# A change to a kernel

A Trainium2 kernel in raw Bass. Each change is traced through the code before it is run; then its result is given, and at the end why.

## The inputs

From the reference program:

~~~python
D_MODEL = 1024
BATCH = 1
SEQ = 256
DEPTH = 1
N_MIXERS = 2
MLSTM_HEADS = 4
MLSTM_DK = 128
MLSTM_DV = D_MODEL // MLSTM_HEADS
MLSTM_CHUNK = 128
QK_WIDTH = MLSTM_HEADS * MLSTM_DK
V_WIDTH = MLSTM_HEADS * MLSTM_DV
N_GATE_COLS = 4 * MLSTM_HEADS
MLSTM_IN_WIDTH = 2 * QK_WIDTH + 2 * V_WIDTH + N_GATE_COLS
FORGET_BIAS = 3.0
POOL_WINDOWS = (2, 4, 8, 16)
POOL_GROUPS = len(POOL_WINDOWS)
POOL_GROUP_WIDTH = D_MODEL // POOL_GROUPS
D_FF = 4 * D_MODEL
PLE_DIM = 256
N_MLSTM_LAYERS = (DEPTH + N_MIXERS - 1) // N_MIXERS
N_POOL_LAYERS = DEPTH // N_MIXERS
EPS = 1e-6
CHUNK = 64
Q_BLOCK = 128
FOX_HEADS = 8
FOX_HEAD_DIM = 64
FOX_WIDTH = FOX_HEADS * FOX_HEAD_DIM
RWKV_HEADS = 8
RWKV_HEAD_DIM = 64
RWKV_WIDTH = RWKV_HEADS * RWKV_HEAD_DIM
W_LORA = 64
A_LORA = 64
G_LORA = 128
GN_EPS = 64e-5
PEER_HEADS = 8
PEER_N_KEYS = 128
PEER_N_EXPERTS = PEER_N_KEYS * PEER_N_KEYS
PEER_HALF = 128
PEER_TOPK = 16
PEER_TOKEN_BLOCK = 128
DN_ALPHA = (2 * DEPTH) ** 0.25
LN_EPS = 1e-5
def setup_inputs(seed=0):
    out = dict(first_inputs(seed))
    for name, value in second_inputs(seed + 1).items():
        if name != "x":
            out[name + "_2"] = value
    return out
def setup_inputs(seed=0):
    import zlib
    import numpy as np
    out = dict(_drawn_inputs(seed))
    spreads = {}
    factors = {'norm_ple': 5.877,
     'ple_gate_b': 26.945,
     'fox_f_bias_2': 38.144,
     'rwkv_w2_2': 8.0,
     'rwkv_k_k_2': 37.732,
     'rwkv_k_a_2': 3.901,
     'rwkv_ln_g_2': 4.872,
     'rwkv_ln_b_2': 33.527,
     'ln1_b_2': 3.963,
     'ln2_b_2': 5.682}
    for name, (base, spread) in spreads.items():
        noise = np.random.default_rng([zlib.crc32(name.encode()), seed]).standard_normal(out[name].shape)
        drawn = base * np.exp(spread * noise) if base else spread * noise
        out[name] = __import__('jax').numpy.asarray(drawn.astype(out[name].dtype))
    for name, factor in factors.items():
        out[name] = (out[name] * factor).astype(out[name].dtype)
    return out
~~~

## The kernel

This version passes the check below. Parts that the changes do not touch are left out, as marked.

~~~python
from contextlib import ExitStack
import concourse.bass as bass
from concourse import mybir
ALU = mybir.AluOpType
ACT = mybir.ActivationFunctionType
F32 = mybir.dt.float32
F32R = mybir.dt.float32r
BF16 = mybir.dt.bfloat16
U32 = mybir.dt.uint32
AX_X = mybir.AxisListType.X
P = 128
S = 256
NT = S // P
# ... lines 14 to 20 left out
FH, FD = 8, 64
# ... lines 22 to 29 left out
PH, NK, TOPK = 8, 128, 16
LISTS = 2 * PH
COUNTS = [
    ("qk", 8), ("v", 8), ("o", 8), ("mix_out", 8), ("w1", 32), ("w2", 32), ("ple_gate", 8), ("ple", 2),
    ("rwkv", RW_CHUNKS), ("fox_qk", 8), ("fox_v", 4), ("gates", 16), ("p_fox", 4), ("p_rwkv", 4), ("w_o", 8),
    ("peer_q", 16), ("keys", 2), ("u", NK), ("v_table", NK),
]
FIRST = {}
_at = 0
for _name, _n in COUNTS:
    FIRST[_name] = _at
    _at += _n
N_ITEMS = _at
RING = 4
# ... lines 44 to 65 left out
def bass_blocks(nc, weights, x_in, p_in, vec_in, rows_in, gate_w_in, lora_in, mb_in, fb_in, out):
    with ExitStack() as ctx:
        base = 16512
        slab = ctx.enter_context(nc.sbuf_tensor("slab", [P, 53208], F32))
        def at(name, shape, dt, offset):
            return nc.alloc_sbuf_tensor_at(name, shape, dt, offset=base + offset)
        H = at("H", [P, NT, D], F32, 0)
        XH = at("XH", [P, KC, S], F32R, 8192)
        XL = at("XL", [P, KC, S], F32R, 16384)
        RAW = at("RAW", [P, RING, D], F32, 24576)
# ... lines 76 to 92 stand in the diff
        A0 = 81664
        M0 = A0 + 114688
        mask_m = at("mask_m", [P, 2, 2, S], F32, M0)
        fpt = at("fpt", [P, 2, 384], F32, M0)
# ... lines 97 to 102 left out
        sel8 = at("sel8", [FH, FH, P], F32, M0 + 10496)
# ... lines 104 to 130 left out
        YFH = at("YFH", [P, 4, S], F32R, A0 + 24576)
        YFL = at("YFL", [P, 4, S], F32R, A0 + 28672)
        YRH = at("YRH", [P, 4, S], F32R, A0 + 32768)
        YRL = at("YRL", [P, 4, S], F32R, A0 + 36864)
# ... lines 135 to 141 stand in the diff
        CR = at("CR", [P, NPAIR, NCH, 2, CH_T], F32, A0 + 49152)
        PK = at("PK", [P, NCH, 2, NPAIR, P], F32, A0 + 57344)
        BKT = at("BKT", [P, NCH, NPAIR, P], F32, A0 + 73728)
        UV = at("UV", [P, NCH, NPAIR, P], F32, A0 + 81920)
# ... lines 146 to 150 left out
        GL = at("GL", [P, NPAIR, NCH], F32, C0 + 7328)
# ... lines 152 to 163 left out
        HS = at("HS", [P, NK, S], F32, A0)
# ... lines 165 to 167 left out
        SC = at("SC", [P, NT, LISTS, NK], F32, R0 + 32768)
# ... lines 169 to 175 left out
        bp = at("bp", [P, PH, TOPK], U32, R0 + 3584)
        bai = at("bai", [P, PH, TOPK], U32, R0 + 4096)
        bbi = at("bbi", [P, PH, TOPK], U32, R0 + 4608)
# ... lines 179 to 189 stand in the diff
        LB2 = at("LB2", [P, D], F32, 20480)
        PS = ctx.enter_context(nc.psum_tensor("PS", [P, 8, 512], F32))
        sems = {}
        def sem(name):
            if name not in sems:
                sems[name] = ctx.enter_context(nc.semaphore(name))
            return sems[name]
        w_landed = [sem(f"w_landed{i}") for i in range(RING)]
        w_hi, w_lo, w_used = sem("w_hi"), sem("w_lo"), sem("w_used")
# ... lines 199 to 204 left out
        def after(name, n=1):
# ... lines 206 to 209 left out
        def _(sp):
            sp.dma_start(H[:, :, :], x_in.rearrange("(t p) d -> p t d", p=P)).then_inc(sem("x_landed"), 16)
            for n in range(RING):
                sp.dma_start(RAW[:, n, :], weights[n]).then_inc(w_landed[n], 16)
            full = (N_ITEMS // RING) * RING
            with sp.Fori(1, N_ITEMS // RING) as i:
                for slot in range(RING):
                    n = i * RING
                    sp.wait_ge(w_lo, n + (slot + 1 - RING))
                    sp.dma_start(RAW[:, slot, :], weights[bass.ds(n + slot, 1)].rearrange("a p d -> p (a d)")).then_inc(w_landed[slot], 16)
            for n in range(full, N_ITEMS):
                sp.wait_ge(w_lo, n + 1 - RING)
                sp.dma_start(RAW[:, n % RING, :], weights[n]).then_inc(w_landed[n % RING], 16)
# ... lines 223 to 227 left out
        def _(pool):
            made = sem("pool_made")
            count = [0]
            def link(ins):
                count[0] += 1
                ins.then_inc(made, 1)
                pool.wait_ge(made, count[0])
# ... lines 235 to 237 left out
            link(nc.gpsimd.memset(ident[:, :], 1.0))
            keep(ident[:, :], [[-1, P]], 0, 1, ALU.is_equal)
            nc.gpsimd.memset(ones_row[:, :], 1.0).then_inc(sem("ident_ready"), 1)
            link(nc.gpsimd.memset(sel4[:, :, :], 1.0))
            keep(sel4[:, :, :], [[-1, MH], [0, P]], 0, 1, ALU.is_equal)
            link(nc.gpsimd.memset(sel8[:, :, :], 1.0))
            keep(sel8[:, :, :], [[-1, FH], [0, P]], 0, 1, ALU.is_equal)
# ... lines 245 to 251 left out
            for half in range(2):
                v = mask_r[64 * half:64 * half + 64, :]
# ... lines 254 to 263 left out
            link(nc.gpsimd.iota(iota_f[:, :], [[1, P]], base=0, channel_multiplier=0,
# ... lines 265 to 270 left out
            full = (N_ITEMS // RING) * RING
# ... lines 272 to 277 left out
        def _(act):
            A = nc.scalar.activation
            feed_at = [0]
            def split_high(n, slot, used=None):
                act.wait_ge(w_landed[slot], landed_value(n))
                if used is not None:
                    act.wait_ge(w_used, used)
                nc.scalar.copy(WH[:, slot, :], RAW[:, slot, :]).then_inc(w_hi, 1)
# ... lines 286 to 292 left out
            def used(n):
                feed(n)
                act.wait_ge(w_used, n + 1)
# ... lines 296 to 302 left out
            def root(r, src, dst, msem):
                act.wait_ge(sem("ms_ready"), msem)
                A(dst, src, ACT.Sqrt).then_inc(sem("sq_ready"), 1)
            def sumsq(r, h_sem, h_val):
                act.wait_ge(sem(h_sem), h_val)
                for t in range(NT):
                    A(XS[:, t, :], H[:, t, :], ACT.Square, accum_out=ST[:, 2 * r + t:2 * r + t + 1]).then_inc(
                        sem("ss_ready"), 1)
            def evac_high(r, gain):
                for c in range(KC):
                    act.wait_ge(sem("tr_ready"), 4 * r + c // 2 + 1)
                    src = PS[:, 4 + c // 2, (c % 2) * S:(c % 2 + 1) * S]
                    A(XH[:, c, :], src, ACT.Copy, scale=col(gain, c) if gain else 1.0).then_inc(sem("xh_ready"), 1)
# ... lines 316 to 318 left out
            nc.scalar.copy(FWH[:, :, :], gw[:, :, 16:24]).then_inc(sem("gwh_ready"), 1)
# ... lines 320 to 325 left out
            A(GA[:, 2:4, :], f2, ACT.Abs).then_inc(sem("g_act"), 1)
            act.wait_ge(sem("g_act"), 1)
            A(GA[:, 2:4, :], GA[:, 2:4, :], ACT.Exp, scale=-1.0).then_inc(sem("g_act"), 1)
            act.wait_ge(sem("g_act"), 2)
            act.wait_ge(sem("consts_ready"), 1)
            A(GA[:, 2:4, :], GA[:, 2:4, :], ACT.Ln, bias=eps_c[0:MH, 0:1]).then_inc(sem("g_act"), 1)
            act.wait_ge(sem("m_ready"), 1)
            A(GA[:, 0:2, :], GA[:, 0:2, :], ACT.Exp, scale=-1.0).then_inc(sem("emt_ready"), 1)
# ... lines 334 to 338 left out
            for e in range(2 * MH):
                act.wait_ge(sem("w_ready"), e + 1)
                A(WE[:, e % 2], WE[:, e % 2], ACT.Exp, scale=-1.0).then_inc(sem("e_ready"), 1)
            act.wait_ge(sem("fin_done"), 2 * MH)
            for t in range(NT):
                for h in range(MH):
                    last = A(XS[:, t, h * MDV:(h + 1) * MDV], hacc[:, t, h * MDV:(h + 1) * MDV], ACT.Square,
                             accum_out=ST[:, 24 + 4 * t + h:25 + 4 * t + h])
# ... lines 347 to 353 left out
            def z_high(m):
                act.wait_ge(sem("zf_ready"), m + 1)
                nc.scalar.copy(ZH[:, m, :], ZF[:, m % 4, :]).then_inc(sem("zh_ready"), 1)
            for m in range(32):
# ... lines 358 to 360 left out
                A(RT[:, m % 4, :], PS[:, 4 + m % 4, 0:S], ACT.Relu).then_inc(sem("relu_ready"), 1)
# ... lines 362 to 369 left out
            nc.scalar.copy(PTH[:, :, :], PS[:, 0, :].rearrange("p (c s) -> p c s", c=2)).then_inc(sem("pth_ready"), 1)
# ... lines 371 to 380 left out
            for m in range(RW_CHUNKS):
# ... lines 382 to 384 left out
                nc.scalar.copy(Z[:, m, 1:S + 1], PS[:, 4 + m % 4, 0:S]).then_inc(sem("b2_out"), 1)
            for m in range(8):
                used(FIRST["fox_qk"] + m)
                nc.scalar.copy(fqk[:, m, :], PS[:, 4 + (RW_CHUNKS + m) % 4, 0:S]).then_inc(sem("b2_out"), 1)
# ... lines 389 to 391 left out
            A(LT[:, 1, :], SH[:, 13, :], ACT.Sigmoid).then_inc(sem("lt_ready"), 1)
            feed(FIRST["fox_v"] + 3)
            act.wait_ge(sem("fr_ready"), 1)
            A(fr[:, 1, :], fr[:, 0, :], ACT.Abs).then_inc(sem("f_act"), 1)
            act.wait_ge(sem("f_act"), 1)
            A(fr[:, 1, :], fr[:, 1, :], ACT.Exp, scale=-1.0).then_inc(sem("f_act"), 1)
            act.wait_ge(sem("f_act"), 2)
            A(fr[:, 1, :], fr[:, 1, :], ACT.Ln, bias=eps_c[0:FH, 0:1]).then_inc(sem("f_act"), 1)
# ... lines 400 to 407 left out
            nc.scalar.copy(GG[:, :, :].rearrange("p c s -> p (c s)"), PS[:, 0:2, :].rearrange("p b n -> p (b n)")).then_inc(
# ... lines 409 to 412 left out
            A(T[1][:, :, :], T[5][:, :, :], ACT.Exp, scale=DECAY)
            A(T[2][:, :, :], T[2][:, :, :], ACT.Exp, scale=-DECAY).then_inc(sem("gdec_ready"), 1)
            def gate_out(g):
                used(FIRST["gates"] + 4 * g + 3)
                for t in range(NT):
                    last = A(SG[:, t, g * 512:(g + 1) * 512], PS[:, 2 * ((g + 1) % 2) + t, :], ACT.Sigmoid)
# ... lines 419 to 424 left out
            def f_exp(h):
                act.wait_ge(sem("fmax_ready"), h + 1)
                s0 = 64 + 8 * (h % 2)
                A(fp[:, h % 2, 0:P], fp[:, h % 2, 0:P], ACT.Exp, bias=ST[:, s0 + 2:s0 + 3], scale=FD ** -0.5,
                  accum_out=ST[:, s0 + 4:s0 + 5])
                A(fp[:, h % 2, P:384], fp[:, h % 2, P:384], ACT.Exp, bias=ST[:, s0 + 3:s0 + 4], scale=FD ** -0.5,
                  accum_out=ST[:, s0 + 5:s0 + 6]).then_inc(sem("fexp_ready"), 1)
            def f_pt(h):
# ... lines 433 to 435 left out
                nc.scalar.copy(fpt[:, h % 2, :], PS[:, 6 + h % 2, 0:384]).then_inc(sem("fpt_ready"), 1)
            for h in range(FH + 1):
                if h < FH:
# ... lines 439 to 441 left out
            act.wait_ge(sem("fo_mm"), FH)
            nc.scalar.copy(YFH[:, :, :].rearrange("p c s -> p (c s)"), PS[:, 0:2, :].rearrange("p b n -> p (b n)")).then_inc(
                sem("yfh_ready"), 1)
            act.wait_ge(sem("bkt_mm"), 1)
            nc.scalar.copy(BKT[:, :, :, :].rearrange("p c q n -> p (c q n)"),
                           PS[:, 0:4, :].rearrange("p b n -> p (b n)")).then_inc(sem("bkt_ready"), 1)
            act.wait_ge(sem("uv_mm"), 1)
            nc.scalar.copy(UV[:, :, :, :].rearrange("p c q n -> p (c q n)"),
                           PS[:, 4:8, :].rearrange("p b n -> p (b n)")).then_inc(sem("uv_ready"), 1)
            for half in range(2):
                for k, (_, _, dst, adds, _) in enumerate(INVERSE):
                    if adds:
                        continue
                    act.wait_ge(sem("inv_mm"), half * len(INVERSE) + k + 1)
                    b = 2 * (k % 4)
                    nc.scalar.copy(inv[dst][:, :, :].rearrange("p u n -> p (u n)"),
                                   PS[0:64, b:b + 2, :].rearrange("p b n -> p (b n)")).then_inc(sem("inv_copied"), 1)
            for c in range(NCH):
                act.wait_ge(sem("u_mm"), c + 1)
                nc.scalar.copy(UV[0:64, c, :, :].rearrange("p q n -> p (q n)"), PS[0:64, 1, :]).then_inc(sem("u_ready"), 1)
                act.wait_ge(sem("y_mm"), c + 1)
                nc.scalar.copy(YT[:, :, c * CH_T:(c + 1) * CH_T],
# ... lines 464 to 466 left out
            nc.scalar.copy(YRH[:, :, :], YC[:, :, :]).then_inc(sem("yrh_ready"), 1)
            feed(FIRST["p_rwkv"] + 3)
            act.wait_ge(w_used, FIRST["p_rwkv"])
# ... lines 470 to 473 left out
            def layer_norm(k, h_val, ms_val):
                act.wait_ge(sem("h_ready"), h_val)
                for t in range(NT):
                    A(XS[:, t, :], H[:, t, :], ACT.Copy, accum_out=ST[:, 80 + 2 * k + t:81 + 2 * k + t]).then_inc(
                        sem("sum_ready"), 1)
                for t in range(NT):
                    act.wait_ge(sem("xc_ready"), 2 * k + t + 1)
                    A(XS[:, t, :], H[:, t, :], ACT.Square, accum_out=ST[:, 88 + 2 * k + t:89 + 2 * k + t]).then_inc(
                        sem("var_ready"), 1)
                root(0, ST[:, 96 + 2 * k:98 + 2 * k], ST[:, 96 + 2 * k:98 + 2 * k], ms_val)
            layer_norm(0, 5, 8)
            evac_high(T_X2, None)
            for m in range(LISTS):
                used(FIRST["peer_q"] + m)
                nc.scalar.copy(QH[:, m, :], PS[:, 4 + m % 4, 0:S]).then_inc(sem("qh_ready"), 1)
            used(FIRST["keys"] + 1)
            for t in range(NT):
                nc.scalar.copy(SC[:, t, :, :].rearrange("p l k -> p (l k)"),
                               PS[:, 4 * t:4 * t + 4, :].rearrange("p b n -> p (b n)")).then_inc(sem("u_bank_free"), 1)
            U0 = FIRST["u"]
            feed(U0 - 1 + 1)
# ... lines 495 to 502 stand in the diff
                        n = 4 * i + RING + c
                        split_high_dyn(U0, n, c)
                    u_evac(i, half, False)
            def split_high_dyn(first, rel, c):
                slot = (first + c) % RING
                act.wait_ge(w_landed[slot], 16 * ((first + c) // RING + 1) + 4 * (rel - c))
                act.wait_ge(w_used, rel + (first + 1 - RING))
                nc.scalar.copy(WH[:, slot, :], RAW[:, slot, :]).then_inc(w_hi, 1)
            with act.Fori(0, NK // 8) as i:
                u_body(i)
            act.wait_ge(sem("bv_ready"), 1)
            A(be[:, :, :, :], be[:, :, :, :], ACT.Exp).then_inc(sem("bexp_ready"), 1)
            act.wait_ge(sem("ijg_ready"), 1)
            act.wait_ge(sem("ijg_mm"), 1)
            nc.scalar.copy(IT[:, :], PS[:, 2, 0:S])
            nc.scalar.copy(JT[:, :], PS[:, 2, S:2 * S])
            nc.scalar.copy(GT[:, :], PS[:, 3, 0:S]).then_inc(sem("ijgT_ready"), 1)
# ... lines 520 to 557 stand in the diff
            layer_norm(1, 7, 9)
        @block.tensor
        def _(pe):
            mm = nc.tensor.matmul
            tp = nc.tensor.transpose
            def transposes(r, src, name, value):
                if value is not None:
                    pe.wait_ge(sem(name), value)
                for c in range(KC):
                    for t in range(NT):
                        last = tp(PS[:, 4 + c // 2, (c % 2) * S + t * P:(c % 2) * S + (t + 1) * P],
                                  src[:, t, c * P:(c + 1) * P], ident[:, :])
                    if c % 2:
                        last.then_inc(sem("tr_ready"), 1)
            def split(pairs, dst, start, stop):
                for k, (a, b) in enumerate(pairs):
                    last = mm(dst, a, b, start=start and k == 0, stop=stop and k == len(pairs) - 1)
                return last
            def form_a(first, groups, per_group, xh, xl, bank=lambda g: 2 * (g % 2), free=None, seed=None, ready=None):
                n = first
                for g in range(groups):
# ... lines 579 to 582 left out
                    for i in range(per_group):
# ... lines 584 to 586 left out
                        for kk in range(2):
                            k = 2 * i + kk
                            wh = WH[:, n % RING, kk * 512:(kk + 1) * 512]
                            wl = WL[:, n % RING, kk * 512:(kk + 1) * 512]
# ... lines 591 to 594 left out
                        last.then_inc(w_used, 1)
                        n += 1
            def form_b(first, count, place, free):
                for m in range(count):
                    n = first + m
                    free(m)
                    pe.wait_ge(w_lo, n + 1)
                    for k in range(KC):
                        wh, wl = WH[:, n % RING, k * P:(k + 1) * P], WL[:, n % RING, k * P:(k + 1) * P]
                        last = split([(wh, XH[:, k, :]), (wh, XL[:, k, :]), (wl, XH[:, k, :])], place(m),
                                     k == 0, k == KC - 1)
                    last.then_inc(w_used, 1)
            def wait(name, value):
                if value > 0:
                    pe.wait_ge(sem(name), value)
# ... lines 610 to 622 left out
            for c in range(4):
                for t in range(NT):
                    last = tp(PS[0:MH, 1 + c // 2, (c % 2) * S + t * P:(c % 2) * S + (t + 1) * P],
                              gtok[:, t, 4 * c:4 * c + 4], ident[:, :])
# ... lines 627 to 790 left out
            for c in range(NCH):
                for q in range(NPAIR):
                    last = tp(PS[:, 4 + c, q * P:(q + 1) * P], BK[:, q, c, :, :].rearrange("p a t -> p (a t)"),
                              ident[:, :])
            last.then_inc(sem("uv_mm"), 1)
            wait("uv_ready", 1)
            for half in range(2):
                wait("inv_in", half + 1)
                adds0 = half * evacuated(len(INVERSE) - 1, True)
                copies0 = half * evacuated(len(INVERSE) - 1, False)
                for k, (a, b, dst, adds, need) in enumerate(INVERSE):
# ... lines 802 to 804 left out
                    X = MINV[:, 2 * half:2 * half + 2, :, :].rearrange("p c u n -> p (c u) n")
                    bank = 2 * (k % 4)
                    for u in range(16):
                        dst = PS[0:64, bank + u // 8, (u % 8) * 64:(u % 8 + 1) * 64]
                        left = X[:, u, :] if a == "X" else inv[a][:, u, :]
                        if b == "I":
                            last = tp(dst, left, ident[0:64, 0:64])
                        else:
                            last = mm(dst, left, X[:, u, :] if b == "X" else inv[b][:, u, :], start=True, stop=True)
                    last.then_inc(sem("inv_mm"), 1)
            wait("inv_added", 2 * evacuated(len(INVERSE) - 1, True))
            for c in range(NCH):
                wait("s_ready", c)
                for q in range(NPAIR):
                    if c:
                        mm(PS[0:64, 0, q * P:(q + 1) * P], CR[:, q, c, 0, :], S2[:, q, :], start=True, stop=True)
                    for h2 in range(2):
                        last = mm(PS[0:64, 0, q * P + 64 * h2:q * P + 64 * h2 + 64], PK[:, c, h2, q, 0:64],
# ... lines 823 to 826 left out
                for q in range(NPAIR):
                    for h2 in range(2):
                        k = q * P + 64 * h2
                        last = mm(PS[0:64, 1, k:k + 64], MINV[:, c, h2 * NPAIR + q, :], ZS[:, k:k + 64], start=True,
# ... lines 831 to 833 left out
                for q in range(NPAIR):
                    last = mm(PS[:, 3, q * P:(q + 1) * P], BKT[:, c, q, :], UV[:, c, q, :], start=True, stop=True)
                last.then_inc(sem("su_mm"), 1)
                wait("yt_ready", c)
                for q in range(NPAIR):
                    if c:
                        mm(PS[:, 2, q * 64:(q + 1) * 64], S2[:, q, :], CR[:, q, c, 1, :], start=True, stop=True)
                    for h2 in range(2):
                        last = mm(PS[64 * h2:64 * h2 + 64, 2, q * 64:(q + 1) * 64], UV[:, c, q, 64 * h2:64 * h2 + 64],
# ... lines 843 to 846 left out
            for b in range(2):
                last = mm(PS[:, 4 + b, :], blk_ones[:, :], YT[:, 2 * b:2 * b + 2, :], start=True, stop=True)
            last.then_inc(sem("gn_mm"), 1)
            wait("ysq_ready", 1)
            for b in range(2):
                last = mm(PS[:, 6 + b, :], blk_ones[:, :], T[0][:, 2 * b:2 * b + 2, :], start=True, stop=True)
# ... lines 853 to 863 left out
            for i in range(2):
                n = FIRST["keys"] + i
                pe.wait_ge(w_lo, n + 1)
                for j in range(LISTS // 2):
                    l = i * (LISTS // 2) + j
                    wh, wl = WH[:, n % RING, j * NK:(j + 1) * NK], WL[:, n % RING, j * NK:(j + 1) * NK]
                    for t in range(NT):
                        h, lo = QH[:, l, t * P:(t + 1) * P], QL[:, l, t * P:(t + 1) * P]
                        last = split([(h, wh), (h, wl), (lo, wh)], PS[:, 4 * t + l // 4, (l % 4) * NK:(l % 4 + 1) * NK],
# ... lines 873 to 879 stand in the diff
                        pe.wait_ge(sem("u_bank_free"), 2 * i + (c // 2 + 1))
                    pe.wait_ge(w_lo, 4 * i + (U0 + c + 1))
                    for k in range(KC):
                        wh, wl = WH[:, slot, k * P:(k + 1) * P], WL[:, slot, k * P:(k + 1) * P]
# ... lines 884 to 889 stand in the diff
            for a in range(3):
                for t in range(NT):
                    k = a * S + t * P
# ... lines 893 to 942 stand in the diff
                pe.wait_ge(w_lo, j + (V0 + 1))
                pe.wait_ge(sem("cl_ready"), j + 1)
                for t in range(NT):
                    h, l = CH[:, c, t * P:(t + 1) * P], CL[:, c, t * P:(t + 1) * P]
                    for half in range(2):
                        wh = WH[:, slot, half * 512:(half + 1) * 512]
# ... lines 949 to 958 stand in the diff
                v_item(NK - 4 + c, c, stop=(c == 3))
        @block.vector
        def _(dve):
# ... lines 962 to 964 left out
            def link(ins):
                steps[0] += 1
                ins.then_inc(step, 1)
                dve.wait_ge(step, steps[0])
            def wait(name, value):
                if value > 0:
                    dve.wait_ge(sem(name), value)
            def used(n):
                dve.wait_ge(w_used, n + 1)
            def mean_eps(dst, src, scale, eps):
                V.tensor_scalar(dst, src, scale, eps, ALU.mult, ALU.add).then_inc(sem("ms_ready"), 1)
            def normed(r, ss_val, root_val):
                wait("ss_ready", ss_val)
                rs = ST[:, 16 + 2 * r:18 + 2 * r]
                mean_eps(rs, ST[:, 2 * r:2 * r + 2], 1.0 / D, EPS)
# ... lines 980 to 986 left out
                                           ALU.subtract).then_inc(sem("xl_ready"), 1)
            def scale_xs(r):
                for t in range(NT):
# ... lines 990 to 997 stand in the diff
            wait("gwh_ready", 1)
            V.tensor_tensor(FWL[:, :, :], gw[:, :, 16:24], plain(FWH[:, :, :]), ALU.subtract)
            V.tensor_tensor(GWL[:, :, :], gw[:, :, :], plain(GWH[:, :, :]), ALU.subtract).then_inc(sem("gwl_ready"), 1)
# ... lines 1001 to 1011 left out
            def qk_copy(m):
                used(FIRST["qk"] + m)
# ... lines 1014 to 1017 left out
            for d in range(2):
                f, i_ = GR[:, 2 * d + 1, :], GR[:, 2 * d, :]
                link(V.scalar_tensor_tensor(GA[:, 0, :], f, 0.0, GA[:, 2 + d, :], ALU.min, ALU.subtract))
                order = slice(None) if d == 0 else slice(None, None, -1)
# ... lines 1022 to 1029 left out
            for g in range(2):
                used(FIRST["v"] + 4 * g + 3)
# ... lines 1032 to 1058 left out
            def finish(e):
# ... lines 1060 to 1062 left out
                den = [ST[:, 44 + 2 * (e % 2) + t:45 + 2 * (e % 2) + t] for t in range(NT)]
# ... lines 1064 to 1071 left out
                both = ST[:, 44 + 2 * (e % 2):46 + 2 * (e % 2)]
# ... lines 1073 to 1167 left out
            V.tensor_scalar(fr[:, 0, :], PS[0:FH, 2, 0:S], fbias[:, 0:1], None, ALU.add).then_inc(sem("fr_ready"), 1)
# ... lines 1169 to 1176 left out
            V.tensor_scalar(fr[:, 2, :], fr[:, 1, :], -float(FD) ** 0.5, None, ALU.mult).then_inc(sem("nc8_ready"), 1)
# ... lines 1178 to 1210 left out
            def f_max(h):
# ... lines 1212 to 1216 left out
                link(V.tensor_tensor_reduce(out=fp[:, h % 2, P:384], in0=PS[:, 4 + h % 2, P:384], in1=mask_f[:, :],
                                            scale=1.0, scalar=3.0 * NEG, op0=ALU.add, op1=ALU.max,
                                            accum_out=ST[:, s0 + 1:s0 + 2]))
                V.tensor_scalar(ST[:, s0 + 2:s0 + 4], ST[:, s0:s0 + 2], -float(FD) ** -0.5, None, ALU.mult).then_inc(
# ... lines 1221 to 1245 left out
            for half in range(2):
# ... lines 1247 to 1252 left out
                V.tensor_tensor(X, inv["P0"][:, :, :], bc(ident[0:64, 0:64]), ALU.add).then_inc(sem("inv_in"), 1)
                wait("inv_in", half + 1)
                for k, (_, _, dst, adds, _) in enumerate(INVERSE):
                    if not adds:
                        continue
                    wait("inv_mm", half * len(INVERSE) + k + 1)
# ... lines 1259 to 1262 left out
                    wait("inv_added", half * evacuated(len(INVERSE) - 1, True) + evacuated(k, True))
# ... lines 1264 to 1300 left out
            for g in range(2):
                wait("xs_ready", 8 + g)
                used(FIRST["p_rwkv"] + 2 * g + 1)
                k = slice(g * 512, (g + 1) * 512)
# ... lines 1305 to 1313 left out
            def layer_norm(k, gain, shift, landed, root_val, ready):
                for t in range(NT):
                    wait("sum_ready", 2 * k + t + 1)
                    m = ST[:, 80 + 2 * k + t:81 + 2 * k + t]
# ... lines 1318 to 1320 left out
                r = ST[:, 96 + 2 * k:98 + 2 * k]
                mean_eps(r, ST[:, 88 + 2 * k:90 + 2 * k], 1.0 / D, LN_EPS)
# ... lines 1323 to 1336 left out
            wait("u_bank_free", NT)
            for t in range(NT):
# ... lines 1339 to 1350 left out
                best(lambda l: SC[:, t, l, :], lambda l: tv[:, l, :], lambda l: ti[:, l, :], LISTS, NK)
                V.tensor_copy(tif[:, :, :], ti[:, :, :])
                pair = tv[:, :, :].rearrange("p (h two) k -> p h two k", two=2)
                shape = [P, PH, TOPK, TOPK]
                link(V.tensor_tensor(cand[:, :, :, :], pair[:, :, 0, :].unsqueeze(3).broadcast_to(shape),
                                     pair[:, :, 1, :].unsqueeze(2).broadcast_to(shape), ALU.add))
# ... lines 1357 to 1363 left out
                for which, place in ((0, baf), (1, bbf)):
                    flat3 = tmp1[:, :, :, :].rearrange("p h k a -> p (h k) a")
                    link(V.tensor_tensor(flat3, iota_f[:, 0:TOPK].unsqueeze(1).broadcast_to([P, P, TOPK]),
                                         place[:, :, :].rearrange("p h k -> p (h k)").unsqueeze(2).broadcast_to(
                                             [P, P, TOPK]), ALU.is_equal))
# ... lines 1369 to 1375 left out
            link(V.tensor_reduce(ST[:, 112:128], both, AX_X, ALU.add))
            link(V.reciprocal(ST[:, 112:128], ST[:, 112:128]))
            for t in range(NT):
                last = V.tensor_tensor(ijg[:, t, 2, :].rearrange("p (h k) -> p h k", h=PH), be[:, t],
                                       ST[:, 112 + 8 * t:120 + 8 * t].unsqueeze(2).broadcast_to([P, PH, TOPK]),
                                       ALU.mult)
            last.then_inc(sem("ijg_ready"), 1)
# ... lines 1383 to 1431 stand in the diff
            for t in range(NT):
                last = V.scalar_tensor_tensor(H[:, t, :], H[:, t, :], DN_ALPHA,
                                              PS[:, 2 * t:2 * t + 2, :].rearrange("p b n -> p (b n)"), ALU.mult, ALU.add)
            last.then_inc(sem("h_ready"), 1)
            layer_norm(1, LG2, LB2, "ln2_landed", 9, "y_ready")
def kernel(**inputs):
# ... lines 1438 to 1448 left out
    fox = 3 * FH * FD + FH
    rw = fox + RW_CHUNKS * P
    parts = {
# ... lines 1452 to 1467 left out
        "keys": a["peer_sub_keys_2"][0].reshape(2, PH, NK, P).transpose(0, 3, 1, 2).reshape(2, P, D),
        "u": a["peer_u_2"][0].reshape(NK, NK, KC, P).transpose(1, 3, 2, 0).reshape(NK, P, D),
        "v_table": a["peer_v_2"][0].reshape(NK, NK, D).transpose(1, 0, 2),
# ... lines 1471 to 1476 left out
    arrays = {
# ... lines 1478 to 1481 left out
        "rows": np.stack([a["norm_final"], a["ple_gate_b"][0], a["ln1_g_2"][0], a["ln1_b_2"][0], a["ln2_g_2"][0],
# ... lines 1483 to 1486 left out
        "fox_bias": a["fox_f_bias_2"][0].reshape(FH, 1),
# ... lines 1488 to 1495 left out
~~~

## The check

Each version is built for the chip and then run in the instruction-level simulator with its race detector on. The run must end, and the outputs must be finite and agree with the reference within bounds. A version can fail by a data race, a semaphore race, a deadlock, NaN or inf, wrong values, a read of memory that it has not written, or a refusal by the build. The simulator fills memory that was never written with NaN and refuses most reads of bytes that still belong to an earlier tile.

## Change 1, to the kernel above

~~~diff
--- before.py
+++ after.py
@@ -76,17 +76,14 @@
         WH = at("WH", [P, RING, D], F32R, 40960)
         WL = at("WL", [P, RING, D], F32R, 57344)
         C0 = 73728
-        ident = at("ident", [P, P], F32, C0)
-        ident_b = at("ident_b", [P, P], BF16, C0 + 512)
-        iota_b = at("iota_b", [P, P], BF16, C0 + 768)
-        iota_f = at("iota_f", [P, P], F32, C0 + 1024)
+        iota_f = at("iota_f", [P, P], F32, C0)
+        ST = at("ST", [P, P], F32, C0 + 512)
+        ident = at("ident", [P, P], F32, C0 + 1024)
         vec = at("vec", [P, N_VEC], F32, C0 + 1536)
-        ST = at("ST", [P, 192], F32, C0 + 1856)
-        ones_row = at("ones_row", [1, P], F32, C0 + 2624)
-        IT = at("IT", [P, S], F32, C0 + 3136)
-        JT = at("JT", [P, S], F32, C0 + 4160)
-        GT = at("GT", [P, S], F32, C0 + 5184)
-        HT = at("HT", [P, S], F32, C0 + 6208)
+        ones_row = at("ones_row", [1, P], F32, C0 + 1856)
+        IT = at("IT", [P, S], F32, C0 + 4160)
+        JT = at("JT", [P, S], F32, C0 + 5184)
+        GT = at("GT", [P, S], F32, C0 + 6208)
         fbias = at("fbias", [FH, 1], F32, C0 + 7232)
         mbias = at("mbias", [MH, 4], F32, C0 + 7264)
         eps_c = at("eps_c", [P, 4], F32, C0 + 7296)
@@ -135,7 +132,7 @@
         fqk = at("fqk", [P, 8, S], F32, A0)
         fv = at("fv", [P, NT, 512], F32, A0 + 32768)
         fp = at("fp", [P, 2, 384], F32, A0 + 36864)
-        fr = at("fr", [FH, 3, S], F32, C0 + 3136)
+        fr = at("fr", [FH, 3, S], F32, C0 + 4160)
         ftok = at("ftok", [P, NT, 8], F32, A0 + 40960)
         lora = at("lora", [P, 2, 512], F32, A0 + 24576)
         BK = at("BK", [P, NPAIR, NCH, 2, CH_T], F32, A0 + 40960)
@@ -179,11 +176,8 @@
         baf = at("baf", [P, PH, TOPK], F32, R0 + 5120)
         bbf = at("bbf", [P, PH, TOPK], F32, R0 + 5632)
         ijg = at("ijg", [P, NT, 3, P], F32, R0 + 6144)
-        A4 = at("A4", [P, 2, 4, P], BF16, 8192)
-        AT4 = at("AT4", [P, 2, 4, P], F32, 10240)
-        hjunk = at("hjunk", [P, 8, P], F32, 14336)
-        A4F = at("A4F", [P, 2, 4, P], F32, 8192)
-        B4F = at("B4F", [P, 2, 4, P], F32, 12288)
+        hot_i = at("hot_i", [P, 2, 2, P], F32, C0 + 1024)
+        hot_j = at("hot_j", [P, 2, 2, NK // 2], F32, C0 + 3072)
         CH = at("CH", [P, RING, S], F32R, 8192)
         CL = at("CL", [P, RING, S], F32R, 12288)
         LG2 = at("LG2", [P, D], F32, 16384)
@@ -495,8 +489,8 @@
             assert feed_at[0] == U0 + RING
             def u_evac(i, half, static):
                 act.wait_ge(w_used, U0 + 4 * i + 2 * half + 2)
-                nc.scalar.copy(HS[:, bass.ds(4 * i + 2 * half, 2), :],
-                               PS[:, half, :].rearrange("p (j s) -> p j s", j=2)).then_inc(sem("u_bank_free"), 1)
+                A(HS[:, bass.ds(4 * i + 2 * half, 2), :], PS[:, half, :].rearrange("p (j s) -> p j s", j=2),
+                  ACT.Gelu).then_inc(sem("u_bank_free"), 1)
             def u_body(i):
                 for half in range(2):
                     for c in (2 * half, 2 * half + 1):
@@ -520,38 +514,28 @@
             with act.Fori(NK // 8, NK // 4) as i:
                 u_body(i)
             feed_at[0] = FIRST["v_table"] + RING
-            def x_evac(q, g, first):
-                act.wait_ge(sem("x_tr"), q + 1)
-                if not first:
-                    act.wait_ge(sem("r_mm"), q - 1)
-                nc.scalar.copy(AT4[:, g, :, :].rearrange("p a n -> p (a n)"),
-                               PS[:, 4 + g, 0:256].bitcast(BF16)).then_inc(sem("at_ready"), 1)
-            for g in range(2):
-                x_evac(g, g, True)
-            with act.Fori(1, S // 8) as i:
-                for g in range(2):
-                    x_evac(2 * i + g, g, False)
-            act.wait_ge(sem("hx_done"), S // 4)
-            A(HT[:, :], HT[:, :], ACT.Gelu).then_inc(sem("gelu_ready"), 1)
+            act.wait_ge(w_used, FIRST["v_table"])
             act.dma_start(LG2[:, :], rows_in[4:5, :].broadcast_to([P, D])).then_inc(sem("ln2_landed"), 16)
             act.dma_start(LB2[:, :], rows_in[5:6, :].broadcast_to([P, D])).then_inc(sem("ln2_landed"), 16)
-            def c_evac(q, g):
-                act.wait_ge(sem("c_mm"), q + 1)
-                nc.scalar.copy(HS[:, :, bass.ds(4 * q, 4)].rearrange("p j a -> p a j"),
-                               PS[:, g, :].rearrange("p (a j) -> p a j", a=4)).then_inc(sem("c_out"), 1)
-            with act.Fori(0, S // 8) as i:
-                for g in range(2):
-                    c_evac(2 * i + g, g)
             V0 = FIRST["v_table"]
             def c_high(j, slot, first=False):
                 if not first:
                     act.wait_ge(w_used, j + (V0 + 1 - RING))
                 nc.scalar.copy(CH[:, slot, :], HS[:, j, :] if isinstance(j, int) else HS[:, bass.ds(j, 1), :].rearrange(
                     "p a s -> p (a s)")).then_inc(sem("ch_ready"), 1)
-            act.wait_ge(sem("c_out"), S // 4)
+            act.wait_ge(sem("gated"), S // 8)
             for c in range(RING):
                 c_high(c, c, True)
-            with act.Fori(0, NK // 4 - 1) as i:
+            with act.Fori(0, NK // 8 - 1) as i:
+                for c in range(4):
+                    split_high_dyn(V0, 4 * i + RING + c, c)
+                    c_high(4 * i + RING + c, c)
+            for c in range(4):
+                split_high_dyn(V0, NK // 2 + c, c)
+            act.wait_ge(sem("gated"), 2 * S // 8)
+            for c in range(4):
+                c_high(NK // 2 + c, c)
+            with act.Fori(NK // 8, NK // 4 - 1) as i:
                 for c in range(4):
                     split_high_dyn(V0, 4 * i + RING + c, c)
                     c_high(4 * i + RING + c, c)
@@ -873,7 +857,18 @@
                                      True, True)
                 last.then_inc(w_used, 1)
             U0 = FIRST["u"]
-            def u_body(i):
+            def gates_of(phase, i, c, first=False):
+                for g in range(2):
+                    pair = 8 * i + (2 * c + g)
+                    if c % 2 == 0 and g == 0 and not first:
+                        pe.wait_ge(sem("gated"), 2 * i + (c // 2 - 1 + phase * (S // 8)))
+                    pe.wait_ge(sem("hot_ready"), pair + (1 + phase * (S // 2)))
+                    for a in range(2):
+                        k = 4 * (c % 2) + 2 * g + a
+                        last = mm(PS[:, 4 + c // 2, k * 64:(k + 1) * 64], hot_i[:, g, a, :], hot_j[:, g, a, :],
+                                  start=True, stop=True)
+                    last.then_inc(sem("gates_mm2"), 1)
+            def u_body(i, phase=None, first=False):
                 for c in range(4):
                     slot = (U0 + c) % RING
                     if c % 2 == 0:
@@ -884,6 +879,8 @@
                         last = split([(wh, XH[:, k, :]), (wh, XL[:, k, :]), (wl, XH[:, k, :])],
                                      PS[:, c // 2, (c % 2) * S:(c % 2 + 1) * S], k == 0, k == KC - 1)
                     last.then_inc(w_used, 1)
+                    if phase is not None:
+                        gates_of(phase, 0 if first else i - NK // 8, c, first)
             with pe.Fori(0, NK // 8) as i:
                 u_body(i)
             wait("ijg_ready", 1)
@@ -893,50 +890,9 @@
                     last = tp(PS[:, 2 + a // 2, (a % 2) * S + t * P:(a % 2) * S + (t + 1) * P], ijg[:, t, a, :],
                               ident[:, :])
             last.then_inc(sem("ijg_mm"), 1)
-            with pe.Fori(NK // 8, NK // 4) as i:
-                u_body(i)
-            def x_transposes(q, g, first):
-                pe.wait_ge(sem("a4_ready"), q + 1)
-                if not first:
-                    pe.wait_ge(sem("at_ready"), q - 1)
-                for a in range(4):
-                    last = tp(PS[:, 4 + g, 64 * a:64 * (a + 1)].bitcast(BF16), A4[:, g, a, :], ident_b[:, :])
-                last.then_inc(sem("x_tr"), 1)
-            def rows(q, g, first):
-                pe.wait_ge(sem("at_ready"), q + 1)
-                if not first:
-                    pe.wait_ge(sem("hx_done"), q - 1)
-                for a in range(4):
-                    t = 4 * q + a
-                    rhs = HS[:, :, t] if isinstance(t, int) else HS[:, :, bass.ds(t, 1)].rearrange("p j a -> p (j a)")
-                    last = mm(PS[:, 6 + g, a * P:(a + 1) * P], AT4[:, g, a, :], rhs, start=True, stop=True)
-                last.then_inc(sem("r_mm"), 1)
-            wait("u_bank_free", 2 + NK // 2)
-            x_transposes(0, 0, True)
-            x_transposes(1, 1, True)
-            rows(0, 0, True)
-            x_transposes(2, 0, False)
-            rows(1, 1, True)
-            with pe.Fori(1, S // 8 - 1) as i:
-                x_transposes(2 * i + 1, 1, False)
-                rows(2 * i, 0, False)
-                x_transposes(2 * i + 2, 0, False)
-                rows(2 * i + 1, 1, False)
-            x_transposes(S // 4 - 1, 1, False)
-            rows(S // 4 - 2, 0, False)
-            rows(S // 4 - 1, 1, False)
-            def coefficients(q, g, first):
-                pe.wait_ge(sem("b4_ready"), q + 1)
-                if not first:
-                    pe.wait_ge(sem("c_out"), q - 1)
-                for a in range(4):
-                    last = mm(PS[:, g, a * P:(a + 1) * P], A4F[:, g, a, :], B4F[:, g, a, :], start=True, stop=True)
-                last.then_inc(sem("c_mm"), 1)
-            for g in range(2):
-                coefficients(g, g, True)
-            with pe.Fori(1, S // 8) as i:
-                for g in range(2):
-                    coefficients(2 * i + g, g, False)
+            u_body(NK // 8, 0, first=True)
+            with pe.Fori(NK // 8 + 1, NK // 4) as i:
+                u_body(i, 0)
             V0 = FIRST["v_table"]
             def v_item(j, c, start=False, stop=False):
                 slot = (V0 + c) % RING
@@ -949,10 +905,14 @@
                         wl = WL[:, slot, half * 512:(half + 1) * 512]
                         last = split([(h, wh), (h, wl), (l, wh)], PS[:, 2 * t + half, :], start, stop)
                 last.then_inc(w_used, 1)
-            wait("c_out", S // 4)
             for c in range(4):
                 v_item(c, c, start=(c == 0))
-            with pe.Fori(1, NK // 4 - 1) as i:
+                gates_of(1, 0, c)
+            with pe.Fori(1, NK // 8) as i:
+                for c in range(4):
+                    v_item(4 * i + c, c)
+                    gates_of(1, i, c)
+            with pe.Fori(NK // 8, NK // 4 - 1) as i:
                 for c in range(4):
                     v_item(4 * i + c, c)
             for c in range(4):
@@ -990,8 +950,6 @@
                     V.tensor_scalar(XS[:, t, :], H[:, t, :], ST[:, 16 + 2 * r + t:17 + 2 * r + t], None,
                                     ALU.mult).then_inc(sem("xs_ready"), 1)
             wait("consts_ready", 1)
-            V.tensor_copy(iota_b[:, :], iota_f[:, :])
-            V.tensor_copy(ident_b[:, :], ident[:, :])
             V.memset(v1[:, :, :, MDV:MDV + 1], 1.0)
             normed(0, 2, 1)
             scale_xs(0)
@@ -1383,49 +1341,48 @@
             wait("ijgT_ready", 1)
             def at_token(x, t):
                 return x[:, t:t + 1] if isinstance(t, int) else x[:, bass.ds(t, 1)]
-            def one_hot_rows(q, g, first):
-                if not first:
-                    dve.wait_ge(sem("x_tr"), q - 1)
-                for a in range(4):
-                    last = V.tensor_scalar(A4[:, g, a, :], iota_b[:, :], at_token(IT, 4 * q + a), None, ALU.is_equal)
-                last.then_inc(sem("a4_ready"), 1)
-            def pick(q, g):
-                dve.wait_ge(sem("r_mm"), q + 1)
-                for a in range(4):
-                    last = V.scalar_tensor_tensor(hjunk[:, 4 * g + a, :], iota_f[:, :], at_token(JT, 4 * q + a),
-                                                  PS[:, 6 + g, a * P:(a + 1) * P], ALU.is_equal, ALU.mult,
-                                                  accum_out=at_token(HT, 4 * q + a))
-                last.then_inc(sem("hx_done"), 1)
-            used(FIRST["v_table"] - 1)
-            one_hot_rows(0, 0, True)
-            one_hot_rows(1, 1, True)
-            with dve.Fori(0, S // 8 - 1) as i:
+            def one_hots(phase, i, c, first=False):
+                half = iota_f[:, phase * (NK // 2):(phase + 1) * (NK // 2)]
                 for g in range(2):
-                    one_hot_rows(2 * i + (g + 2), g, False)
-                    pick(2 * i + g, g)
-            for g in range(2):
-                pick(S // 4 - 2 + g, g)
-            wait("gelu_ready", 1)
-            link(V.tensor_tensor(HT[:, :], HT[:, :], GT[:, :], ALU.mult))
-            def coefficient_rows(q, g, first):
-                if not first:
-                    dve.wait_ge(sem("c_mm"), q - 1)
-                for a in range(4):
-                    t = 4 * q + a
-                    V.tensor_scalar(A4F[:, g, a, :], iota_f[:, :], at_token(IT, t), None, ALU.is_equal)
-                    last = V.tensor_scalar(B4F[:, g, a, :], iota_f[:, :], at_token(JT, t), at_token(HT, t),
-                                           ALU.is_equal, ALU.mult)
-                last.then_inc(sem("b4_ready"), 1)
-            for g in range(2):
-                coefficient_rows(g, g, True)
-            with dve.Fori(1, S // 8) as i:
-                for g in range(2):
-                    coefficient_rows(2 * i + g, g, False)
+                    if not first:
+                        dve.wait_ge(sem("gates_mm2"), 8 * i + (2 * c + g - 1 + phase * (S // 2)))
+                    for a in range(2):
+                        t = 16 * i + (4 * c + 2 * g + a)
+                        V.tensor_scalar(hot_i[:, g, a, :], iota_f[:, :], at_token(IT, t), None, ALU.is_equal)
+                        last = V.tensor_scalar(hot_j[:, g, a, :], half, at_token(JT, t), at_token(GT, t), ALU.is_equal,
+                                               ALU.mult)
+                    last.then_inc(sem("hot_ready"), 1)
+            def gate(phase, i, b):
+                dve.wait_ge(sem("gates_mm2"), 8 * i + (4 * b + 4 + phase * (S // 2)))
+                t = 16 * i + 8 * b
+                tokens = slice(t, t + 8) if isinstance(t, int) else bass.ds(t, 8)
+                hs = HS[:, phase * (NK // 2):(phase + 1) * (NK // 2), tokens]
+                V.tensor_tensor(hs, hs, PS[:, 4 + b, :].rearrange("p (a j) -> p j a", a=8), ALU.mult).then_inc(
+                    sem("gated"), 1)
             def c_low(j, c):
                 dve.wait_ge(sem("ch_ready"), j + 1)
                 hs = HS[:, j, :] if isinstance(j, int) else HS[:, bass.ds(j, 1), :].rearrange("p a s -> p (a s)")
                 V.tensor_tensor(CL[:, c, :], hs, plain(CH[:, c, :]), ALU.subtract).then_inc(sem("cl_ready"), 1)
-            with dve.Fori(0, NK // 4) as i:
+            wait("u_bank_free", NT + NK // 4)
+            for c in range(4):
+                one_hots(0, 0, c, first=(c == 0))
+                if c % 2:
+                    gate(0, 0, c // 2)
+            with dve.Fori(1, S // 16) as i:
+                for c in range(4):
+                    one_hots(0, i, c)
+                    if c % 2:
+                        gate(0, i, c // 2)
+            wait("u_bank_free", NT + NK // 2)
+            for c in range(4):
+                c_low(c, c)
+            with dve.Fori(0, S // 16) as i:
+                for c in range(4):
+                    one_hots(1, i, c)
+                    if c % 2:
+                        gate(1, i, c // 2)
+                    c_low(4 * i + RING + c, c)
+            with dve.Fori(S // 16 + 1, NK // 4) as i:
                 for c in range(4):
                     c_low(4 * i + c, c)
             used(N_ITEMS - 1)
~~~

### Trace

1. Hunks in order.
- Layout: `ident_b`, `iota_b` and `HT` go. `iota_f` moves to C0, `ST` to C0+512 with 128 columns, `ident` to C0+1024, `ones_row` to C0+1856, and `IT`, `JT`, `GT` to C0+4160, +5184, +6208.
- `fr` moves to C0+4160.
- `A4`, `AT4`, `hjunk`, `A4F`, `B4F` go. `hot_i` at C0+1024 and `hot_j` at C0+3072 arrive.
- ACT `u_evac` applies Gelu. `x_evac` and `c_evac` go, and `c_high` is split into two halves behind `gated`.
- PE: `gates_of` writes banks 4 and 5, interleaved with u items and v items, with `gates_mm2`.
- DVE: `one_hots`, `gate` and a rearranged `c_low` use `hot_ready`, `gated` and `gates_mm2`. The bf16 copies go.

2. Layout bytes from C0: `iota_f` 0–512, `ST` 512–1024, `ident` 1024–1536, `vec` from 1536, `ones_row` 1856–2368, `hot_i` 1024–3072 (2·2·128·4), `hot_j` 3072–4096 (2·2·64·4), then `IT`/`JT`/`GT` 4160–7232. `fr` takes 3·256·4 = 3072 bytes and ends at 7232, where `fbias` begins. Printed uses of `ST` reach column 127 (`120 + 8 * t` at t=1 ends at 128). Uses in omitted lines cannot be checked.

3. Does `hot_i` destroy `ident`, `vec` or `ones_row` while they are needed? The last printed use of `ident` is the ijg transposes, which end in `ijg_mm`. ACT waits on that before raising `ijgT_ready`, and DVE runs `wait("ijgT_ready", 1)` before any one-hot. The later layer norm uses `LG2`/`LB2`, `ST` and neither `ident` nor `vec` in printed lines. The overlap is ordered.

4. Are the values right? The u item j leaves [i, token] in PSUM, so HS is [i, j, token], now after Gelu. For a token, `hot_i` [k, 128] against `hot_j` [k, 64] times `GT` gives the summed gate at [i, j]. Gelu taken densely and then multiplied by the summed gate equals the old coefficient sum, repeated pairs included. The token index 16i+4c+2g+a maps to bank 4+c//2, column block 4(c%2)+2g+a, and `gate` reads it as `(a j) -> p j a` with a=8: [P, 64, 8] on both sides. The DVE op has one PSUM input, fp32, legal.

5. Phase 0 counts. Pair p = 8i+2c+g reuses slot g after pair p−2, needing `gates_mm2` ≥ p−1; the code waits exactly that. PE writes gate group q = 2i+c//2 after `gated` ≥ q−1. With i=0 both groups skip the wait; i=1, c=0 waits for 1; i=15, c=2 waits for 30. Totals at the end of the phase: `gates_mm2` 128, `hot_ready` 128, `gated` 32. `gate(0, 0, 0)` comes after c=1 and waits for 4, which PE provides after its second u item. PE can reach that: ACT evacuates u banks without waiting for DVE.

6. Could phase 0 race with ACT evacuation? DVE waits `u_bank_free` ≥ 2+32 = 34, so j 0–63 are written. ACT then writes j 64–127, disjoint from `HS[:, 0:64, ...]`. Gates sit in banks 4 and 5, u output in 0 and 1. The skill page on PSUM ties collisions to bank and quadrant; these banks are different. For bank 4 itself, the `gated` waits alternate PE and DVE.

7. CH and CL cover XH, and LG2/LB2 cover XL. Are the u matmuls finished? ACT runs `act.wait_ge(w_used, FIRST["v_table"])` before the DMAs and before `c_high`. CL is written only after `ch_ready`, hence after that. For banks 0 and 1, v item 0 waits `cl_ready` 1, and DVE had passed `u_bank_free` ≥ 66 by then. Closed by those waits.

8. ACT in the v stage: `gated` ≥ 32, then `c_high(0..3)`, so `ch_ready` = 4. The loop i=0..14 does j = 4i+4+c, that is 4..63, so `ch_ready` = 64. Next come splits 64..67, then `act.wait_ge(sem("gated"), 2 * S // 8)`, which is 512//8 = 64, and only then `c_high(64..67)`.

9. DVE in phase 1, first trip i=0: `one_hots(1,0,0)` waits 127 and 128, both reached. `c_low(4, 0)` waits `ch_ready` 5; ACT gives it after v item 0, whose `cl_ready` 1 came from the static `c_low`. At c=1, `gate(1,0,0)` waits `gates_mm2` 132; PE reaches it after v item 1. A middle trip i=7 does `c_low(32..35)`, needing `ch_ready` 33..36, and ACT supplies these without any wait on `gated`. These trips run.

10. Last trip, i=15: does `c_low(4 * i + RING + c, c)` stay within the first half? At c=0 it is j = 60+4+0 = 64, and the wait is `dve.wait_ge(sem("ch_ready"), j + 1)` = 65. That needs `c_high(64)`, behind `gated` ≥ 64. At this point DVE has raised `gated` 32 times in phase 0 and 2·15 = 30 in phase 1, total 62. The last two, `gate(1,15,0)` and `gate(1,15,1)`, come at c=1 and c=3 of this same trip, after the blocked `c_low(64, 0)` on the same in-order queue. DVE waits for `ch_ready` 65, and ACT cannot give it.

11. Can PE or anyone else break it? `ch_ready` is raised in printed code only by `c_high`, `gated` only by `gate`. PE performs v items 60 and 61, then `gates_of(1, 15, 1)` waits `hot_ready` for pair 122, 251, which DVE has not issued; `w_used` stops at V0+62. ACT is in fact held already at `split_high_dyn(V0, 66, 2)`, needing V0+63. Every engine involved depends on DVE, which depends on ACT. Timing does not matter.

12. Remaining: DVE's last loop begins at i=17, j=68, confirming that 64..67 belong to trip 15 and are not issued elsewhere. The CL slots are protected through the `w_used` waits of ACT. In phase 1, `gate` touches j 64–127 while ACT reads j below 64, so no race comes first.

13. Weighing: no earlier race, range fault or numeric fault was found in printed lines. The remaining doubt is `ST` columns in omitted lines. The cycle DVE `c_low(64, 0)` → ACT `gated` 64 → DVE `gate(1, 15, ...)` is certain on every schedule. The forecast is that the run stops with engines waiting on each other late in the v stage.

Verdict before the run: it deadlocks (chance of passing: 3 in 100).

### Result

The version deadlocked.

~~~text
DeadlockException: Deadlock detected!
simulate(): machine quiescent with 15 timeline(s) still parked — deadlock:
  Core 0: DVE waits for ACT, ACT waits for PE, PE waits for DVE.
  The program has branches, so an instruction said to be still to come may never run.
  Core 0: DVE is stuck at I-9268 (FusedRegOps, just before kernel.py:1365): ch_ready (Sem187) is 64 and must be >= 65. ACT I-1681 (TensorCopy, kernel.py:524) would add 1, but comes 4 instructions after I-1675, where ACT is stuck; 7 more instructions would add to it.
  Core 0: ACT is stuck at I-1675 (TensorCopy, kernel.py:504): w_used (Sem106) is 372 and must be >= 373. PE I-6996 (Matmult, kernel.py:558) adds 1 on each pass of its loop, and PE is stuck in that loop at I-7035; 11 more instructions would add to it.
  Core 0: PE is stuck at I-7035 (Matmult, kernel.py:868): hot_ready (Sem233) is 250 and must be >= 251. DVE I-8847 (TensorScalarPtr, kernel.py:1352) adds 1 on each pass of its loop, and DVE is stuck in that loop at I-9268; 7 more instructions would add to it.
  Core 0: PL is stuck at I-299 (TensorTensor, kernel.py:263): w_hi (Sem104) is 376 and must be >= 377. ACT I-1675 (TensorCopy
~~~

## Trying a fix

Steps 10 and 11 found it: DVE's `ch_ready` 64 against 65 is `c_low(64, 0)`, PE's `hot_ready` 250 against 251 is pair 122, and ACT's `w_used` 372 against 373 is V0+63. Trip 15 must finish its gates before any `c_low` from 64 on.

~~~diff
--- before.py
+++ after.py
@@ -1377,5 +1377,5 @@
             for c in range(4):
                 c_low(c, c)
-            with dve.Fori(0, S // 16) as i:
+            with dve.Fori(0, S // 16 - 1) as i:
                 for c in range(4):
                     one_hots(1, i, c)
@@ -1383,5 +1383,9 @@
                         gate(1, i, c // 2)
                     c_low(4 * i + RING + c, c)
-            with dve.Fori(S // 16 + 1, NK // 4) as i:
+            for c in range(4):
+                one_hots(1, S // 16 - 1, c)
+                if c % 2:
+                    gate(1, S // 16 - 1, c // 2)
+            with dve.Fori(S // 16, NK // 4) as i:
                 for c in range(4):
                     c_low(4 * i + c, c)
~~~

Trip 14 supplies `cl_ready` 64, so PE can run v items 60 to 63 beside the peeled gates. `gated` then reaches 64, ACT raises `ch_ready` 65 to 68, and the last DVE loop covers 64 to 127 once each. Totals stay equal and no storage is added. The risk is a fault hidden behind the deadlock: a value error in the dense gating, or an unprinted use of moved constants. Chance of passing: 88 in 100.

The patched version passed the check.

The run confirms that the peeled trip ends the deadlock and that no second fault showed in the simulator; the patched version was not run on a chip. The patch cures the fault: every wait keeps its count. It gives up no workable overlap, since no `c_low` from 64 on can run before the last gate of trip 15, and costs four one-hot and two gate steps written out. The two hunks were tested only together, so neither is proven alone.

## Why change 1 failed

The rule comes from the code's own semaphores: a wait on an in-order queue is never met if the increment it needs depends on work later in that queue. Before the change, DVE's loop over `c_low` stood after all of `coefficient_rows`, and ACT's one wait for all the coefficients, `act.wait_ge(sem("c_out"), S // 4)`, stood before its first `c_high`. No step of `coefficient_rows` came later on DVE than a `c_low`.

A chip would hang too (not run): the waits can never be met, and the Trainium skill's page on debugging hangs lists unsatisfiable semaphore waits as a cause.

The trace in hindsight. The forecast was right, by the true cause. Steps 10 and 11 decided it, and they hold. The message's 373 and 372 stand in the relation that step 11 gives, though V0 itself depends on the unprinted `RW_CHUNKS`. The result settles where the engines stop. Step 13's doubt about `ST` columns in left-out lines is settled for the simulator: the patched version keeps the same layout and passes. So do the values of the gating and the second half of the v stage, which the failing run never reached.

To carry over. When a loop that runs one group ahead is merged with the work that unlocks the next half, trace its last trip: check that no look-ahead wait depends, directly or through other engines, on work that the same engine issues later.
